# A change to a kernel

A Trainium2 kernel in Tile. Each change is traced through the code before it is run; then its result is given, and at the end why.

## The inputs

From the reference program:

~~~python
D_MODEL = 1024
BATCH = 1
SEQ = 128
DEPTH = 2
DEC_BATCH = 1
DEC_SEQ = 256
PAST_LEN = 128
GRID_W = 64
CHUNK = 128
MLSTM_HEADS = 4
MLSTM_HD = D_MODEL // (2 * MLSTM_HEADS)
MLSTM_W = MLSTM_HEADS * MLSTM_HD
N_GATE_COLS = 4 * MLSTM_HEADS
CONV_W = D_MODEL // 2
CONV_K = 31
CONV_PAD = CONV_K // 2
RET_HEADS = 4
RET_HD = D_MODEL // (2 * RET_HEADS)
RET_W = RET_HEADS * RET_HD
N_BRANCH = 3
FFN_HIDDEN = -(-8 * D_MODEL // (3 * 256)) * 256
ROPE_BASE = 10000.0
LN_EPS = 1e-5
DEEPNORM_ALPHA = (2.0 * DEPTH) ** 0.25
DEEPNORM_BETA = (8.0 * DEPTH) ** -0.25
IN_SIZES = (MLSTM_W, MLSTM_W, MLSTM_W, MLSTM_W, N_GATE_COLS, CONV_W, CONV_W,
            RET_W, RET_W, RET_W, RET_W, N_BRANCH * D_MODEL)
IN_WIDTH = sum(IN_SIZES)
kernel_name = 'hybrid_mlstm_conformer_retention_diffusion_step'
~~~

The reference program's inputs, by name, type and shape:

~~~text
x_prompt: float32 [1, 128, 1024]
x_sample: float32 [1, 256, 1024]
state_mlstm_C: float32 [1, 2, 2, 4, 128, 128]
state_mlstm_n: float32 [1, 2, 2, 4, 128]
state_mlstm_m: float32 [1, 2, 2, 4]
state_ret_S: float32 [1, 2, 2, 4, 128, 128]
c: float32 [1, 1024]
c_ctx: float32 [1024]
ada_w: float32 [2, 1024, 6144]
ada_b: float32 [2, 6144]
in_w: float32 [2, 1024, 8208]
mlstm_gate_b: float32 [2, 4, 4]
mlstm_norm_w: float32 [2, 512]
mlstm_out_w: float32 [2, 512, 1024]
conv_w: float32 [2, 31, 512]
conv_b: float32 [2, 512]
conv_ln_w: float32 [2, 512]
conv_ln_b: float32 [2, 512]
conv_out_w: float32 [2, 512, 1024]
ret_decay: float32 [2, 2, 4]
ret_norm_w: float32 [2, 512]
ret_out_w: float32 [2, 512, 1024]
out_w: float32 [2, 1024, 1024]
ln1_w: float32 [2, 1024]
ln1_b: float32 [2, 1024]
ln2_w: float32 [2, 1024]
ln2_b: float32 [2, 1024]
ffn_w13: float32 [2, 1024, 5632]
ffn_w2: float32 [2, 2816, 1024]
~~~

## The kernel

This version passes the check below. Parts that the changes do not touch are left out, as marked.

~~~python
from contextlib import ExitStack
import numpy as np
import concourse.bass as bass
import concourse.tile as tile
from concourse import mybir
from concourse._compat import with_exitstack
F32 = mybir.dt.float32
F32R = mybir.dt.float32r
AF = mybir.ActivationFunctionType
ALU = mybir.AluOpType
P = 128
D = 1024
KT = 8
T = 384
NT = 3
DEPTH = 2
NH = 4
W = 512
FF = 2816
KF = FF // P
CK = 31
PAD = 15
CW = 399
UW = 429
ALPHA = (2.0 * DEPTH) ** 0.25
KSC = 128.0 ** -0.5
EPS = 1e-5
BIG = 3.0e38
M6 = 11
WRAW = 3
WADA = 1
TAPS1, TAPS2 = 2.0, 4.5
FILL = 0.3
LEADN = 4
AORD = {(0, 0): ((1, 1, 0, 16),), (0, 1): ((0, 1),), (0, 4): ((1, 2, 0, 16),), (0, 5): ((0, 2),),
        (1, 3): ((1, 3, 0, 16),), (1, 5): ((0, 3),)}
URG = 200
AFF = 5
WHI = 5
WLO = 4
NB = {512: 3, 429: 4, T: 6, 256: 4, P: 4}
O_MQ, O_MK, O_MV, O_MO, O_MG = 0, 512, 1024, 1536, 2048
O_CA, O_CG = 2064, 2576
O_RQ, O_RK, O_RV, O_RG, O_GM = 3088, 3600, 4112, 4624, 5136
C_ID, C_SELM, C_UO = 0, 128, 130
C_OL, C_MF, C_MB, C_J = C_UO + 128, C_UO + 384, C_UO + 512, C_UO + 768
C_SEL = C_J + 4
C_DIST = C_SEL + 8
C_COS = C_DIST + T
C_SIN = C_COS + 256
C_S16 = C_SIN + 256
C_W = C_S16 + 16
def const_array():
    f = np.float32
    a = np.zeros((P, C_W), f)
    j = np.arange(P)[:, None]
# ... lines 57 to 83 left out
    for c in range(16):
        a[c, C_S16 + c] = 1
        a[16 + c, C_S16 + c] = 1
    return a
@with_exitstack
def tile_kernel(ctx: ExitStack, tc: tile.TileContext, a: dict, o: list):
    nc = tc.nc
    mm = nc.tensor.matmul
    tr = nc.tensor.transpose
    act = nc.scalar.activation
    tt = nc.vector.tensor_tensor
    ts_ = nc.vector.tensor_scalar
    stt = nc.vector.scalar_tensor_tensor
    y_prompt, y_sample, new_C, new_n, new_m, new_S = o
    ctx.enter_context(nc.allow_non_contiguous_dma(reason="small vectors and strided weight columns"))
    cst = ctx.enter_context(tc.tile_pool(name="cst", bufs=1))
    wp = ctx.enter_context(tc.tile_pool(name="wp", bufs=1))
    big = ctx.enter_context(tc.tile_pool(name="big", bufs=1))
    sm = ctx.enter_context(tc.tile_pool(name="sm", bufs=1))
    pp = ctx.enter_context(tc.tile_pool(name="pp", bufs=8, space=bass.MemoryType.PSUM))
    dr = ctx.enter_context(tc.tile_pool(name="dr", bufs=1, space=bass.MemoryType.DRAM))
    def psum(name="ps"):
        return pp.tile([P, 512], F32, tag="ps", name=name)
    def m6(shape=(P, 4, T), dt=F32, name="m6"):
        return big.tile(list(shape), dt, tag="m6", name=name, bufs=M6)
    def tmp(shape, tag, bufs=2, dt=F32):
        n = 1
        for v in shape[1:]:
            n *= v
        if n in NB and bufs != 1:
            return sm.tile(list(shape), dt, tag=f"w{n}", name=tag, bufs=NB[n])
        return sm.tile(list(shape), dt, tag=tag, name=tag, bufs=bufs)
    threads = []
    fillers = []
    dvq = []
    rate = {"fill": 0.0, "acc": 0.0, "taps": 0.0, "tacc": 0.0}
    def urgent():
        return tc.high_priority(offset=URG)
    def spawn(gen, delay=0):
        th = [delay, gen]
        threads.append(th)
        return th
    def step(th):
        try:
            th[0] = next(th[1]) or 0
        except StopIteration:
            threads.remove(th)
    def finish(th):
        while th in threads:
            step(th)
    def fill(n=1):
        for _ in range(min(n, len(fillers))):
            fillers.pop(0)()
    def taps(n):
        for _ in range(min(n, len(dvq))):
            dvq.pop(0)()
    def tick(w=1.0):
        for th in list(threads):
            if th[0] > 0:
                th[0] -= 1
            else:
                step(th)
        rate["acc"] += w * rate["fill"]
        while rate["acc"] >= 1.0:
            rate["acc"] -= 1.0
            fill()
        rate["tacc"] += w * rate["taps"]
        n = int(rate["tacc"])
        rate["tacc"] -= n
        taps(n)
    craw = cst.tile([P, 2, KT], F32, tag="craw", name="craw")
    nc.sync.dma_start(craw[:, 0, :], a["c_ctx"].rearrange("(k p) -> p k", p=P))
    nc.sync.dma_start(craw[:, 1, :], a["c"].rearrange("o (k p) -> p (o k)", p=P))
    cc = cst.tile([P, C_W], F32, tag="cc", name="cc")
    nc.sync.dma_start(cc[:, 0:C_UO], a["consts"][:, 0:C_UO])
    ident = cc[:, C_ID:C_ID + P]
    selm = cc[:, C_SELM:C_SELM + 2]
    UO = cc[:, C_UO:C_UO + P]
    OL = cc[:, C_OL:C_OL + 256]
    MF = cc[:, C_MF:C_MF + 256]
    MB = cc[:, C_MB:C_MB + 256]
    jcol = [cc[:, C_J + i:C_J + i + 1] for i in range(4)]
    dist = cc[:, C_DIST:C_DIST + T]
    cosE = cc[:, C_COS:C_COS + 256]
    sinE = cc[:, C_SIN:C_SIN + 256]
    sel16 = cc[0:32, C_S16:C_S16 + 16]
    x = [cst.tile([P, D], F32, tag=f"x{t}", name=f"x{t}") for t in range(NT)]
    cs = cst.tile([P, KT, 32], F32, tag="cs", name="cs")
    nc.vector.memset(cs, 0.0)
    for m in range(2):
        act(cs[:, :, m], craw[:, m, :], AF.Silu)
    half = cst.tile([P, 4], F32, tag="half", name="half")
    nc.gpsimd.memset(half, -0.5)
    def split(hi, lo, src):
        nc.scalar.copy(hi, src)
        tt(lo, src, hi.bitcast(F32), op=ALU.subtract)
    def wraw(src, nk=4):
        raw = wp.tile([P, 4, 512], F32, tag="wraw", name="wraw", bufs=WRAW)[:, 0:nk, :]
        nc.sync.dma_start(raw, src.rearrange("(k p) f -> p k f", p=P))
        return raw
    def whl(shape, *srcs):
        hi = wp.tile(shape, F32R, tag="whi", name="whi", bufs=WHI)
        lo = wp.tile(shape, F32R, tag="wlo", name="wlo", bufs=WLO)
        k = 0
        for src in srcs:
            n = src.shape[1]
            split(hi[:, k:k + n, :], lo[:, k:k + n, :], src)
            k += n
        return hi, lo
    def wrows(src, nk):
        out = []
        for k0 in range(0, nk, 4):
            n = min(4, nk - k0)
            raw = wraw(src[k0 * P:(k0 + n) * P, :], n)
            for k in range(0, n, 2):
                hi, lo = whl([P, 2, 512], raw[:, k:k + 2, :])
                out += [(hi[:, i, :], lo[:, i, :]) for i in range(2)]
        return out
    def wcols(src, nk, ncols):
        cw = 1024 // nk
        for c0 in range(0, ncols, 512):
            n = min(512, ncols - c0)
            raws = []
            for k in range(0, nk, 4):
                raw = wp.tile([P, 4, n], F32, tag="wraw", name="wraw", bufs=WRAW)
                nc.sync.dma_start(raw, src[k * P:(k + 4) * P, c0:c0 + n].rearrange("(k p) f -> p k f", p=P))
                raws.append(raw)
            for q0 in range(0, n, 2 * cw):
                parts = [whl([P, nk, cw], *[r[:, :, q:q + cw] for r in raws]) for q in range(q0, min(n, q0 + 2 * cw), cw)]
                for hi, lo in parts:
                    for j in range(0, cw, P):
                        yield [(hi[:, k, j:j + P], lo[:, k, j:j + P]) for k in range(nk)]
    def accum(out, pairs, first=True, last=True):
        n = len(pairs)
        for i, ((sh, sl), (vh, vl)) in enumerate(pairs):
            mm(out, sh, vh, start=(first and i == 0), stop=False)
            mm(out, sh, vl, start=False, stop=False)
            mm(out, sl, vh, start=False, stop=(last and i == n - 1))
    class Act:
        def __init__(self, nk, name):
            self.t = [(m6(dt=F32R, name=name + "h"), m6(dt=F32R, name=name + "l")) for _ in range((nk + 3) // 4)]
        def part(self, k, s=slice(0, T)):
            h, l_ = self.t[k // 4]
            return h[:, k % 4, s], l_[:, k % 4, s]
        def put(self, k, src):
            split(*self.part(k), src)
        def put4(self, q, t, src):
            s = slice(t * P, (t + 1) * P)
            h, l_ = self.t[q]
            split(h[:, :, s], l_[:, :, s], src)
    def colsA(src, ncols, ha, nk, evac, first=0):
        for j, w in enumerate(wcols(src, nk, ncols)):
            ps = psum()
            accum(ps[:, 0:T], [(w[k], ha.part(k)) for k in range(nk)])
            evac(ps[:, 0:T], first + j)
            tick(nk / KT)
    def tokB(ha, w, t, mid=None):
        ps = psum()
        s = slice(t * P, (t + 1) * P)
        pairs = [(ha.part(k, s), w[k]) for k in range(len(w))]
        if mid is None:
            accum(ps, pairs)
        else:
            n = len(w) * LEADN // 8
            accum(ps, pairs[:n], True, False)
            mid()
            accum(ps, pairs[n:], False, True)
        return ps
    def make_hT(ha, t, S, B):
        m = 0 if t == 0 else 1
        for q in range(2):
            ps = psum()
            for j in range(4):
                f = 4 * q + j
                tr(ps[:, j * P:(j + 1) * P], x[t][:, f * P:(f + 1) * P], ident)
            with urgent():
                hf = tmp((P, 4, P), "hf")
                for j in range(4):
                    f = 4 * q + j
                    act(hf[:, j, :], ps[:, j * P:(j + 1) * P], AF.Identity,
                        bias=B[:, f, m:m + 1], scale=S[:, f, m:m + 1])
                h, l_ = ha.t[q]
                s = slice(t * P, (t + 1) * P)
                nc.vector.tensor_copy(h[:, :, s], hf)
                tt(l_[:, :, s], hf, h[:, :, s].bitcast(F32), op=ALU.subtract)
    def rstd(out, var, shape):
        ve = tmp(shape, "rs_ve")
        ts_(ve, var, EPS, None, op0=ALU.add)
        nc.gpsimd.tensor_tensor(out, ve, half[:, 0:shape[1]], op=ALU.pow)
    def log_sigmoid(out, src, n):
        ab = tmp(n, "ls_ab", 1)
# ... lines 275 to 277 left out
        mn = tmp(n, "ls_mn", 1)
        ts_(mn, src, 0.0, None, op0=ALU.min)
        d = tmp(n, "ls_d", 1)
        ts_(d, e, 2.0, None, op0=ALU.add)
        r = tmp(n, "ls_r", 1)
        nc.vector.reciprocal(r, d)
        s = tmp(n, "ls_s", 1)
        tt(s, e, r, op=ALU.mult)
        s2 = tmp(n, "ls_s2", 1)
        tt(s2, s, s, op=ALU.mult)
        p = tmp(n, "ls_p0", 1)
        ts_(p, s2, 1.0 / 17.0, None, op0=ALU.mult)
        for i in range(7, 0, -1):
            q = tmp(n, f"ls_p{i % 2}", 1)
            stt(q, p, 1.0 / (2 * i + 1), s2, op0=ALU.add, op1=ALU.mult)
            p = q
        q = tmp(n, "ls_q", 1)
        stt(q, p, 1.0, s, op0=ALU.add, op1=ALU.mult)
        stt(out, q, -2.0, mn, op0=ALU.mult, op1=ALU.add)
    modT = [cst.tile([P, 3, 16, 2], F32, tag=f"modT{l}", name=f"modT{l}") for l in range(DEPTH)]
    gdr = [[[dr.tile([1, D], F32, tag=f"g{l}{s}{m}", name=f"g{l}{s}{m}") for m in range(2)] for s in range(2)]
           for l in range(DEPTH)]
    def mrows():
        rows = sm.tile([P, 512], F32, tag="mrows", name="mrows", bufs=1)
        nc.gpsimd.memset(rows, 0.0)
        return rows
    def ada_steps(l, b):
        st = {}
        def one(k):
            def go():
                if k == 0:
                    st["ps"] = psum("adaps")
                    rows = st["rows"] = mrows()
                    for m in range(2):
                        nc.sync.dma_start(rows[m::32],
                                          a["ada_b"][l, b * 2048:(b + 1) * 2048].rearrange("(g n) -> g n", n=512))
                wt = wp.tile([P, 2048], F32, tag="wada", name="wada", bufs=WADA)
                nc.sync.dma_start(wt, a["ada_w"][l, k * P:(k + 1) * P, b * 2048:(b + 1) * 2048])
                for g in range(4):
                    mm(st["ps"][32 * g:32 * g + 32, :], cs[:, k, :], wt[:, 512 * g:512 * g + 512],
                       start=(k == 0), stop=(k == KT - 1))
                if k == KT - 1:
                    rows = st["rows"]
                    tt(rows, st["ps"], rows, op=ALU.add)
                    if b > 0:
                        g0 = 0 if b == 1 else 2
                        for m in range(2):
                            for g in range(2):
                                r = 32 * (g0 + g) + m
                                nc.gpsimd.dma_start(gdr[l][b - 1][m][0:1, g * 512:(g + 1) * 512], rows[r:r + 1, :])
            return go
        def fin():
            ps = psum()
            for q in range(4):
                tr(ps[:, q * P:(q + 1) * P], st["rows"][:, q * P:(q + 1) * P], ident)
            nc.vector.tensor_copy(
                modT[l][:, b, :, :].rearrange("p (g q) m -> p q g m", q=4),
                ps.rearrange("p (q g r) -> p q g r", q=4, r=32)[:, :, :, 0:2])
        return [one(k) for k in range(KT)] + [fin]
    def mod_affine(shift, scale, w, b):
        S = tmp((P, KT, 2), "modS")
        ts_(S, scale, 1.0, None, op0=ALU.add)
        B = tmp((P, KT, 2), "modB")
        for m in range(2):
            tt(B[:, :, m], S[:, :, m], b, op=ALU.mult)
            tt(B[:, :, m], B[:, :, m], shift[:, :, m], op=ALU.add)
            tt(S[:, :, m], S[:, :, m], w, op=ALU.mult)
        return S, B
    def ln_consts(l, s):
        srcs = [gdr[l][s][m][0:1, :] for m in range(2)] + [a[f"ln{s + 1}_{nm}"][l:l + 1, :] for nm in ("w", "b")]
        tiles = [m6((P, 3, 512), name="lnc") for _ in range(3)]
        got = []
        for i in range(8):
            g = tiles[i // 3][:, i % 3, :]
            hf = i % 2
            nc.sync.dma_start(g, srcs[i // 2][:, hf * 512:(hf + 1) * 512].to_broadcast([P, 512]))
            got.append(g)
        return {(k, hf): got[2 * k + hf] for k in range(4) for hf in range(2)}
    bns = {}
    def resid(t, hf, ps, lc, first, stats):
        s = slice(hf * 512, (hf + 1) * 512)
        g = tmp((P, 512), "gmix")
        tt(g, ps, lc[0 if t == 0 else 1, hf], op=ALU.mult)
        if first:
            stt(x[t][:, s], x[t][:, s], ALPHA, g, op0=ALU.mult, op1=ALU.add)
        else:
            tt(x[t][:, s], x[t][:, s], g, op=ALU.add)
        if stats:
            if hf == 0:
                bns[t] = tmp((P, 2, 6), f"bn{t}", 1)
            nc.vector.bn_stats(bns[t][:, hf, :], x[t][:, s])
    def norm(t, lc=None):
        mv = tmp((P, 2), "mv")
        nc.vector.bn_aggr(mv, bns.pop(t))
        rs = tmp((P, 1), "rs")
        rstd(rs, mv[:, 1:2], (P, 1))
        for hf in range(2):
            v = x[t][:, hf * 512:(hf + 1) * 512]
            if lc is None:
                ts_(v, v, mv[:, 0:1], rs, op0=ALU.subtract, op1=ALU.mult)
            else:
                stt(v, v, mv[:, 0:1], lc[2, hf], op0=ALU.subtract, op1=ALU.mult)
                stt(v, v, rs, lc[3, hf], op0=ALU.mult, op1=ALU.add)
    def affines(lc):
        for t in range(NT):
            for hf in range(2):
                v = x[t][:, hf * 512:(hf + 1) * 512]
                tc.keep_in_program_order(tt(v, v, lc[2, hf], op=ALU.mult))
                tt(v, v, lc[3, hf], op=ALU.add)
                yield 0
    def proj(src, w, lc, first, final=False, after=None):
        nk = w.shape[0] // P
        late = []
        for hf in range(2):
            wl = wrows(w[:, hf * 512:(hf + 1) * 512], nk)
            for t in range(NT):
                ps = tokB(src, wl, t)
                if final and hf == 1:
                    with urgent():
                        resid(t, hf, ps, lc, first, final)
                        norm(t, lc if after is None else None)
                else:
                    resid(t, hf, ps, lc, first, final)
                if final and hf == 1:
                    if after is None:
                        put_out(t)
                    else:
                        late.append(t)
                        if len(late) > 1:
                            after(late.pop(0))
                tick()
        return lambda: [after(t) for t in late]
    def put_out(t):
        for hf in range(2):
            s = slice(hf * 512, (hf + 1) * 512)
            if t == 0:
                nc.sync.dma_start(y_prompt[0, :, s], x[0][:, s])
            else:
                nc.sync.dma_start(y_sample[0, (t - 1) * P:t * P, s], x[t][:, s])
    def pv(l, v, n):
        return pvec[:, l, v:v + n]
    def put_v(dst, e):
        return lambda ps, t: nc.scalar.copy(dst[:, t, :, 0:e], ps.rearrange("p (h e) -> p h e", e=e))
    def alloc_v():
        v1 = sm.tile([P, NT, NH, 129], F32, tag="v1", name="v1", bufs=1)
        nc.gpsimd.memset(v1[:, :, :, 128:129], 1.0)
        return v1
    def mixing(l, ha, v1, rv):
        inw = a["in_w"][l]
        C0 = sm.tile([P, 2, NH, 129], F32, tag="st", name="C0", bufs=1)
# ... lines 428 to 441 left out
        R = tmp((P, T), "R", 1)
        RM = tmp((P, T), "RM", 1, F32R)
# ... lines 444 to 446 left out
        def gates(ps):
            GG = m6((P, NT, 3, P), name="GG")
# ... lines 449 to 455 left out
            with urgent():
                nc.vector.tensor_copy(natG, pt[:, 0:48].rearrange("p (t c) -> p t c", c=16))
                gv = natG.rearrange("p t (d g h) -> p t d g h", d=2, g=2)
                X = tmp((P, NT, 2, NH), "X", 1)
# ... lines 460 to 497 left out
        def scores(kT, qT, h):
            b1, b2 = psum("sc1"), psum("sc2")
            mm(b1[:, 0:P], kT[:, h, 0:P], qT[:, h, 0:P], start=True, stop=True)
            mm(b1[:, P:T], kT[:, h, P:256], qT[:, h, P:T], start=True, stop=True)
            mm(b2[:, 0:256], kT[:, h, 256:T], qT[:, h, P:T], start=True, stop=True)
            return b1, b2
        def knat(kT):
            ps = psum()
            for h in range(NH):
                tr(ps[:, h * P:(h + 1) * P], kT[:, h, 0:P], ident)
            kn = sm.tile([P, NH, P], F32, tag="kn", name="kn", bufs=1)
            nc.scalar.copy(kn, ps.rearrange("p (h e) -> p h e", e=P))
            return kn
        def headnorm(src, dst, h):
            mvv = tmp((P, NT, 2), "hmv")
            for t in range(NT):
                bn = tmp((P, 6), "hbn")
                nc.vector.bn_stats(bn, src[t])
                nc.vector.bn_aggr(mvv[:, t, :], bn)
            rs = tmp((P, NT), "hrs")
            rstd(rs, mvv[:, :, 1], (P, NT))
            nb = tmp((P, NT), "hnb")
            stt(nb, mvv[:, :, 0], -1.0, rs, op0=ALU.mult, op1=ALU.mult)
            for t in range(NT):
                act(dst[:, t, h, :], src[t], AF.Identity, bias=nb[:, t:t + 1], scale=rs[:, t:t + 1])
# ... lines 523 to 596 left out
        def rheads():
            hcN = m6((P, NT, NH, P), name="hcN")
            hc.append(hcN)
            S0 = sm.tile([P, 2, NH, P], F32, tag="st", name="S0", bufs=1)
# ... lines 601 to 612 left out
            for h in range(NH):
# ... lines 614 to 642 left out
                ob = psum("rvo")
                mm(ob[:, 0:P], pa[:, 0:P], rv[:, 0, h, :], start=True, stop=True)
                for i in range(2):
                    s = slice(P + i * P, 256 + i * P)
                    mm(ob[:, s], pa[:, P + i * P:256 + i * P], rv[:, 1, h, :], start=True, stop=False)
                    mm(ob[:, s], pb[:, i * P:(i + 1) * P], rv[:, 2, h, :], start=False, stop=False)
                    mm(ob[:, s], qx[0][:, i * P:(i + 1) * P], S0[:, 0, h, :], start=False, stop=False)
                    mm(ob[:, s], qx[1][:, i * P:(i + 1) * P], S0[:, 1, h, :], start=False, stop=True)
                sn = psum("snew")
                for d in range(2):
                    mm(sn[:, d * P:(d + 1) * P], kws[d], rv[:, 0, h, :], start=True, stop=True)
                cns = tmp((P, 2, P), "cns", 1)
                nc.scalar.copy(cns, sn[:, 0:256].rearrange("p (d e) -> p d e", e=P))
                nc.gpsimd.dma_start(new_S[0, l, :, h].rearrange("d p e -> p d e"), cns)
                headnorm([ob[:, t * P:(t + 1) * P] for t in range(NT)], hcN, h)
        def roped(dst, sc):
            def go(ps, j):
                xs = tmp((P, T), "ropex")
                act(xs[:, P:T], ps[:, P:T], AF.Copy, scale=sc)
                act(dst[:, j, 0:P], ps[:, 0:P], AF.Copy, scale=sc)
                sh = tmp((P, 256), "ropes")
                nc.vector.stream_shuffle(sh, xs[:, P:T], [i ^ 1 for i in range(32)])
                tt(sh, sh, sinE, op=ALU.mult)
                tt(dst[:, j, P:T], xs[:, P:T], cosE, op=ALU.mult)
                tt(dst[:, j, P:T], dst[:, j, P:T], sh, op=ALU.add)
            return go
        def put_sig(ps, j):
            act(xc[:, j, :], ps, AF.Sigmoid)
        def put_u(ps, j):
            s_ = xc[:, j, :]
            u = tmp((P, UW), "u")
            nc.gpsimd.memset(u, 0.0)
            tt(u[:, PAD:PAD + P], ps[:, 0:P], s_[:, 0:P], op=ALU.mult)
            tt(u[:, 2 * PAD + P:2 * PAD + T], ps[:, P:T], s_[:, P:T], op=ALU.mult)
            st = {}
            def tap(k):
                def go():
                    wk = cwt[:, l, 4 * k + j:4 * k + j + 1]
                    if k == 0:
                        st["a"] = tmp((P, UW), "cacc")
                        ts_(st["a"][:, 0:CW], u[:, 0:CW], wk, pv(l, V_CB + j, 1), op0=ALU.mult, op1=ALU.add)
                    elif k < CK - 1:
                        ac = st["a"][:, 0:CW]
                        tc.keep_in_program_order(stt(ac, u[:, k:k + CW], wk, ac, op0=ALU.mult, op1=ALU.add))
                    else:
                        for o0, o1, n in ((0, 0, P), (P, P + PAD, 256)):
                            stt(xc[:, j, o0:o0 + n], u[:, k + o1:k + o1 + n], wk, st["a"][:, o1:o1 + n],
                                op0=ALU.mult, op1=ALU.add)
                return go
            dvq.extend(tap(k) for k in range(CK))
        def put_mo(ps, j):
            act(moT[:, j, :], ps, AF.Sigmoid)
        def put_rg(ps, j):
            s_ = tmp((P, T), "sig")
            act(s_, ps, AF.Sigmoid)
            tt(rgT[:, j, :], ps, s_, op=ALU.mult)
        def gated(src, gT, vec, A_):
            for h in range(NH):
                ps = psum()
                for t in range(NT):
                    tr(ps[:, t * P:(t + 1) * P], src[:, t, h, :], ident)
                f = tmp((P, T), "gf")
                stt(f, ps[:, 0:T], pv(l, vec + h, 1), gT[:, h, :], op0=ALU.mult, op1=ALU.mult)
                A_.put(h, f)
                yield 0
        wg = tmp((P, KT, 16), "wg")
        nc.sync.dma_start(wg, inw[:, O_MG:O_MG + 16].rearrange("(k p) f -> p k f", p=P))
        wgr = tmp((P, KT, 32), "wgr", 2, F32R)
        split(wgr[:, :, 0:16], wgr[:, :, 16:32], wg)
        ps = psum()
        for k in range(KT):
            for i in range(2):
                mm(ps[0:32, 0:T], wgr[:, k, :], ha.part(k)[i], start=(k == 0 and i == 0), stop=(k == KT - 1 and i == 1))
        thG = spawn(gates(ps[0:32, 0:T]))
        tick()
        mqT, mkT = m6(name="mqT"), m6(name="mkT")
        colsA(inw[:, O_MQ:O_MQ + W], W, ha, KT, lambda p_, j: nc.scalar.copy(mqT[:, j, :], p_))
        colsA(inw[:, O_MK:O_MK + W], W, ha, KT, lambda p_, j: act(mkT[:, j, :], p_, AF.Copy, scale=KSC))
        finish(thG)
        haN = m6((P, NT, NH, P), name="haN")
        rqT, rkT = m6(name="rqT"), m6(name="rkT")
        hc = []
        def heads():
            yield from mheads()
            yield from rheads()
        thH = spawn(heads())
        colsA(inw[:, O_RQ:O_RQ + W], W, ha, KT, roped(rqT, 1.0))
        colsA(inw[:, O_RK:O_RK + W], W, ha, KT, roped(rkT, KSC))
        xc = m6((P, NH, T), name="xc")
        rate["taps"] = TAPS1
        colsA(inw[:, O_CG:O_CG + W], W, ha, KT, put_sig)
        colsA(inw[:, O_CA:O_CA + W], W, ha, KT, put_u)
        moT = m6(name="moT")
        colsA(inw[:, O_MO:O_MO + W], W, ha, KT, put_mo)
        hA = Act(4, "hA")
        thA = spawn(gated(haN, moT, V_MN, hA))
        rgT = m6(name="rgT")
        colsA(inw[:, O_RG:O_RG + W], W, ha, KT, put_rg)
        finish(thA)
        finish(thH)
        rate["taps"] = TAPS2
        hC = Act(4, "hC")
        thC = spawn(gated(hc[0], rgT, V_RN, hC))
        mg = [m6(name="mg0"), m6(name="mg1")]
        def branch(br, ow, src, first, ready):
            for c0 in range(0, D, 512):
                g0 = O_GM + br * D + c0
                sg = []
                def put_g(p_, j):
                    s_ = tmp((P, T), "sig")
                    act(s_, p_, AF.Sigmoid)
                    sg.append(s_)
                def put_y(p_, j):
                    f = c0 // P + j
                    dst = mg[f // 4][:, f % 4, :]
                    if first:
                        tt(dst, p_, sg[j], op=ALU.mult)
                    else:
                        tt(sg[j], p_, sg[j], op=ALU.mult)
                        tt(dst, dst, sg[j], op=ALU.add)
                colsA(inw[:, g0:g0 + 512], 512, ha, KT, put_g)
                ready()
                colsA(a[ow][l][:, c0:c0 + 512], 512, src, 4, put_y)
        def conv_norm():
            taps(1000)
            xn = m6((P, NT, 512), name="xn")
            for t in range(NT):
                ps = psum()
                for j in range(NH):
                    tr(ps[:, j * P:(j + 1) * P], xc[:, j, t * P:(t + 1) * P], ident)
                bn = tmp((P, 6), "hbn")
                nc.vector.bn_stats(bn, ps)
                mv = tmp((P, 2), "mv")
                nc.vector.bn_aggr(mv, bn)
                rs = tmp((P, 1), "rs")
                rstd(rs, mv[:, 1:2], (P, 1))
                ts_(xn[:, t, :], ps, mv[:, 0:1], rs, op0=ALU.subtract, op1=ALU.mult)
            yield 1
            for j in range(NH):
                ps = psum()
                for t in range(NT):
                    tr(ps[:, t * P:(t + 1) * P], xn[:, t, j * P:(j + 1) * P], ident)
                f = tmp((P, T), "gf")
                act(f, ps[:, 0:T], AF.Silu, scale=pv(l, V_CLW + j, 1), bias=pv(l, V_CLB + j, 1))
                hB.put(j, f)
        branch(0, "mlstm_out_w", hA, True, lambda: None)
        finish(thC)
        branch(2, "ret_out_w", hC, False, lambda: None)
        hB = Act(4, "hB")
        thB = spawn(conv_norm())
        branch(1, "conv_out_w", hB, False, lambda: finish(thB))
        rate["taps"] = 0
        mA = Act(8, "mA")
        for f in range(KT):
            mA.put(f, mg[f // 4][:, f % 4, :])
        return mA
    def ffn_in(l, h2, k0, n, lead=None):
        fA = Act(n, "fA")
        w = a["ffn_w13"][l]
        c0 = k0 * P
        if lead is not None:
            sgB = []
            wl = wrows(w[:, FF + c0:FF + c0 + 512], KT)
            for t in range(NT):
                ps = tokB(h2, wl, t, lead if t == NT - 2 else None)
                s_ = tmp((P, 512), "sgB")
                act(s_, ps, AF.Silu)
                sgB.append(s_)
                tick()
            wl = wrows(w[:, c0:c0 + 512], KT)
            def turn(t):
                ps = psum()
                for j in range(4):
                    tr(ps[:, j * P:(j + 1) * P], sgB[t][:, j * P:(j + 1) * P], ident)
                fA.put4(0, t, ps.rearrange("p (j c) -> p j c", c=P))
            for t in range(NT):
                ps = tokB(h2, wl, t)
                tt(sgB[t], ps, sgB[t], op=ALU.mult)
                if t:
                    turn(t - 1)
                tick()
            late = [lambda: turn(NT - 1)]
            c0 += 512
        else:
            late = []
        for c1 in range(c0, (k0 + n) * P, 256):
            sg = {}
            def put_g(ps, j):
                sg[j] = tmp((P, T), "sig")
                act(sg[j], ps, AF.Silu)
            def put_a(ps, j):
                f = tmp((P, T), "gf")
                tt(f, ps, sg[j], op=ALU.mult)
                fA.put(j, f)
            colsA(w[:, FF + c1:FF + c1 + 256], 256, h2, KT, put_g, c1 // P - k0)
            for f in late:
                f()
            late = []
            colsA(w[:, c1:c1 + 256], 256, h2, KT, put_a, c1 // P - k0)
        return fA
    ha = Act(KT, "h1")
    inw = a["in_w"][0]
    S = tmp((P, KT, 2), "modS")
    B = tmp((P, KT, 2), "modB")
    v1 = alloc_v()
    def ada_load(q):
        tiles = [m6((P, 6, 256), name="adaq") for _ in range(3)]
# ... lines 850 to 854 left out
        rows = tiles[2][:, 4:6, :].rearrange("p a n -> p (a n)")
# ... lines 856 to 865 left out
    for f in range(KT):
        ps = psum()
# ... lines 868 to 872 left out
        else:
            nc.vector.tensor_copy(dst, ps[:, 0:T])
    def ada_part(q, u0, u1, st={}):
        tiles, rows = aq[q]
        if u0 == 0:
            st["ps"] = psum("adaps")
        ps = st["ps"]
        for u in range(u0, u1):
            s, k = divmod(u, 8)
            g = k % 4
            mm(ps[32 * g:32 * g + 32, s * 256:(s + 1) * 256], cs[:, k, :], tiles[u // 6][:, u % 6, :],
               start=(k < 4), stop=(k >= 4))
        if u1 == 16:
            tt(rows, ps, rows, op=ALU.add)
    def ada_mod(q):
        rows = aq[q][1]
        pm = psum("modps")
        for i in range(4):
            mm(pm[:, 2 * i:2 * i + 2], rows[:, i * P:(i + 1) * P], selm, start=True, stop=True)
        nc.vector.tensor_copy(B[:, 2 * q:2 * q + 2, :].rearrange("p f m -> p (f m)"), pm[:, 0:4])
        ts_(S[:, 2 * q:2 * q + 2, :].rearrange("p f m -> p (f m)"), pm[:, 4:8], 1.0, None, op0=ALU.add)
        for f in (2 * q, 2 * q + 1):
            hf = tmp((P, T), "hfs")
            src = xT[f // 4][:, f % 4, :]
            for m, s in ((0, slice(0, P)), (1, slice(P, T))):
                act(hf[:, s], src[:, s], AF.Identity, bias=B[:, f, m:m + 1], scale=S[:, f, m:m + 1])
            h, l_ = ha.part(f)
            nc.vector.tensor_copy(h, hf)
            tt(l_, hf, h.bitcast(F32), op=ALU.subtract)
    ada_part(0, 0, 16)
# ... lines 903 to 905 left out
    def load_v(h):
        for i, off in enumerate((O_MV, O_RV)):
            raws[h, i] = wraw(inw[h * 512:h * 512 + 512, off:off + 512])
    for q in range(4):
        if q == 0:
# ... lines 911 to 917 left out
        for i in range(2):
            k0 = (2 * q) % 4
            hi, lo = whl([P, 2, 512], raws[q // 2, i][:, k0:k0 + 2, :])
            for t in range(NT):
                if q == 0:
                    vacc[i, t] = psum("vacc")
                accum(vacc[i, t], [(ha.part(2 * q + k, slice(t * P, (t + 1) * P)), (hi[:, k, :], lo[:, k, :]))
                                   for k in range(2)], q == 0, q == 3)
                for fn, *args in AORD.get((q, n), ()):
                    (ada_part if fn else ada_mod)(*args)
                n += 1
    rv = m6((P, NT, NH, P), name="rv")
    for i, dst in enumerate((v1, rv)):
        for t in range(NT):
            put_v(dst, P)(vacc[i, t], t)
    nc.sync.dma_start(cc[:, C_UO:C_W], a["consts"][:, C_UO:C_W])
    sel = cst.tile([P, 8], F32R, tag="sel", name="sel")
    nc.scalar.copy(sel, cc[:, C_SEL:C_SEL + 8])
    rd = cst.tile([P, 16], F32, tag="rd", name="rd")
    nc.sync.dma_start(rd, a["ret_decay"].rearrange("l d h -> (l d h)").partition_broadcast(P))
    lg = cst.tile([P, 16], F32, tag="lg", name="lg")
    pvec = cst.tile([P, DEPTH, P], F32, tag="pvec", name="pvec")
    cwt = cst.tile([P, DEPTH, P], F32, tag="cwt", name="cwt")
    V_MN, V_CB, V_CLW, V_CLB, V_RN, V_L1W, V_L1B, V_L2W, V_L2B = 0, 4, 8, 12, 16, 20, 28, 36, 44
    def vectors():
        log_sigmoid(lg, rd, (P, 16))
        for l in range(DEPTH):
            vr = tmp((P, P), "vr")
            nc.gpsimd.memset(vr, 0.0)
            for r0, nm, n in ((V_MN, "mlstm_norm_w", 4), (V_CB, "conv_b", 4), (V_CLW, "conv_ln_w", 4),
                              (V_CLB, "conv_ln_b", 4), (V_RN, "ret_norm_w", 4), (V_L1W, "ln1_w", 8),
                              (V_L1B, "ln1_b", 8), (V_L2W, "ln2_w", 8), (V_L2B, "ln2_b", 8)):
                nc.sync.dma_start(vr[r0:r0 + n, :], a[nm][l].rearrange("(n p) -> n p", p=P))
            cr = tmp((P, P), "vr")
            nc.gpsimd.memset(cr, 0.0)
            nc.sync.dma_start(cr[0:124, :], a["conv_w"][l].rearrange("k (n p) -> (k n) p", p=P))
            yield 1
            ps = psum()
            tr(ps[:, 0:P], vr, ident)
            tr(ps[:, P:256], cr, ident)
            nc.vector.tensor_copy(pvec[:, l, :], ps[:, 0:P])
            nc.vector.tensor_copy(cwt[:, l, :], ps[:, P:256])
    spawn(vectors())
    fillers += ada_steps(0, 1) + ada_steps(0, 2) + ada_steps(1, 0) + ada_steps(1, 1) + ada_steps(1, 2)
    rate["fill"] = FILL
    aff = []
    for l in range(DEPTH):
        mA = mixing(l, ha, v1, rv)
        while l == 0 and len(fillers) > 27:
            fill()
        while aff:
            finish(aff.pop())
        S2, B2 = mod_affine(modT[l][:, 1, 8:16, :], modT[l][:, 2, 0:8, :], pv(l, V_L1W, 8), pv(l, V_L1B, 8))
        h2 = Act(KT, "h2")
        lc = ln_consts(l, 0)
        def after1(t):
            make_hT(h2, t, S2, B2)
            if t == NT - 1:
                aff.append(spawn(affines(lc), AFF))
        lead = proj(mA, a["out_w"][l], lc, True, True, after1)
        lc2 = None
        for k0, n in ((0, 8), (8, 6), (14, 8)):
            fA = ffn_in(l, h2, k0, n, lead if k0 == 0 else None)
            if lc2 is None:
                lc2 = ln_consts(l, 1)
            w2 = a["ffn_w2"][l, k0 * P:(k0 + n) * P, :]
            while aff:
                finish(aff.pop())
            if k0 + n < KF:
                proj(fA, w2, lc2, k0 == 0)
            elif l + 1 < DEPTH:
                while len(fillers) > 18:
                    fill()
                S1, B1 = mod_affine(modT[l + 1][:, 0, 0:8, :], modT[l + 1][:, 0, 8:16, :],
                                    pv(l, V_L2W, 8), pv(l, V_L2B, 8))
                ha = Act(KT, "h1")
                def after2(t):
                    make_hT(ha, t, S1, B1)
                    if t == NT - 1:
                        aff.append(spawn(affines(lc2), AFF))
                lead2 = proj(fA, w2, lc2, False, True, after2)
                v1 = alloc_v()
                rv = m6((P, NT, NH, P), name="rv")
                for off, dst in ((O_MV, v1), (O_RV, rv)):
                    wl = wrows(a["in_w"][l + 1][:, off:off + 512], KT)
                    for t in range(NT):
                        put_v(dst, P)(tokB(ha, wl, t, lead2 if t == NT - 2 and off == O_MV else None), t)
                        tick()
            else:
                proj(fA, w2, lc2, False, True)
_INS = ['x_prompt', 'x_sample', 'state_mlstm_C', 'state_mlstm_n', 'state_mlstm_m', 'state_ret_S', 'c', 'c_ctx',
        'ada_w', 'ada_b', 'in_w', 'mlstm_gate_b', 'mlstm_norm_w', 'mlstm_out_w', 'conv_w', 'conv_b', 'conv_ln_w',
        'conv_ln_b', 'conv_out_w', 'ret_decay', 'ret_norm_w', 'ret_out_w', 'out_w', 'ln1_w', 'ln1_b', 'ln2_w',
        'ln2_b', 'ffn_w13', 'ffn_w2']
_OUTS = [(1, 128, 1024), (1, 256, 1024), (1, 2, 2, 4, 128, 128), (1, 2, 2, 4, 128), (1, 2, 2, 4), (1, 2, 2, 4, 128, 128)]
def kernel(**inputs):
    import concourse.bacc as _bacc
# ... lines 1015 to 1017 left out
    for name in _INS:
        v = np.ascontiguousarray(inputs[name])
        arrays[f"in_{name}_dram"] = v
        args[name] = nc.dram_tensor(f"in_{name}_dram", v.shape, mybir.dt.from_np(v.dtype), kind="ExternalInput").ap()
    v = const_array()
    arrays["consts_dram"] = v
    args["consts"] = nc.dram_tensor("consts_dram", v.shape, F32, kind="ExternalInput").ap()
    outs = [nc.dram_tensor(f"out_{i}_dram", s, F32, kind="ExternalOutput").ap() for i, s in enumerate(_OUTS)]
    with tile.TileContext(nc) as tc:
        tile_kernel(tc, args, outs)
    r = _run(nc, [arrays], core_ids=[0])
    return tuple(r.results[0][f"out_{i}_dram"] for i in range(len(_OUTS)))
~~~

## The check

Each version is built for the chip and then run in the instruction-level simulator with its race detector on. The run must end, and the outputs must be finite and agree with the reference within bounds. A version can fail by a data race, a semaphore race, a deadlock, NaN or inf, wrong values, a read of memory that it has not written, or a refusal by the build. The simulator fills memory that was never written with NaN and refuses most reads of bytes that still belong to an earlier tile. Tile gives a tile its slot at its first write; tiles of one tag take their slots in the order in which the code first writes them, while other ready work may be reordered; a deadlock over slots is found when the kernel is built.

## Change 1, to the kernel above

~~~diff
--- before.py
+++ after.py
@@ -28,8 +28,9 @@
 BIG = 3.0e38
 M6 = 11
 WRAW = 3
-WADA = 1
-TAPS1, TAPS2 = 2.0, 4.5
+WADA = 2
+ADV = 0.7
+TAPS1, TAPS2 = 2.6, 3.2
 FILL = 0.3
 LEADN = 4
 AORD = {(0, 0): ((1, 1, 0, 16),), (0, 1): ((0, 1),), (0, 4): ((1, 2, 0, 16),), (0, 5): ((0, 2),),
@@ -116,7 +117,8 @@
     threads = []
     fillers = []
     dvq = []
-    rate = {"fill": 0.0, "acc": 0.0, "taps": 0.0, "tacc": 0.0}
+    adq = []
+    rate = {"fill": 0.0, "acc": 0.0, "taps": 0.0, "tacc": 0.0, "ada": 0.0, "aacc": 0.0}
     def urgent():
         return tc.high_priority(offset=URG)
     def spawn(gen, delay=0):
@@ -151,6 +153,11 @@
         n = int(rate["tacc"])
         rate["tacc"] -= n
         taps(n)
+        rate["aacc"] += w * rate["ada"]
+        while rate["aacc"] >= 1.0:
+            rate["aacc"] -= 1.0
+            if adq:
+                adq.pop(0)()
     craw = cst.tile([P, 2, KT], F32, tag="craw", name="craw")
     nc.sync.dma_start(craw[:, 0, :], a["c_ctx"].rearrange("(k p) -> p k", p=P))
     nc.sync.dma_start(craw[:, 1, :], a["c"].rearrange("o (k p) -> p (o k)", p=P))
@@ -172,6 +179,10 @@
     nc.vector.memset(cs, 0.0)
     for m in range(2):
         act(cs[:, :, m], craw[:, m, :], AF.Silu)
+    one2 = cst.tile([P, 2, 32], F32, tag="one2", name="one2")
+    nc.vector.memset(one2, 0.0)
+    for m in range(2):
+        nc.vector.memset(one2[:, m, m:m + 1], 1.0)
     half = cst.tile([P, 4], F32, tag="half", name="half")
     nc.gpsimd.memset(half, -0.5)
     def split(hi, lo, src):
@@ -311,11 +322,14 @@
                     for m in range(2):
                         nc.sync.dma_start(rows[m::32],
                                           a["ada_b"][l, b * 2048:(b + 1) * 2048].rearrange("(g n) -> g n", n=512))
-                wt = wp.tile([P, 2048], F32, tag="wada", name="wada", bufs=WADA)
-                nc.sync.dma_start(wt, a["ada_w"][l, k * P:(k + 1) * P, b * 2048:(b + 1) * 2048])
+                wts = []
+                for i in range(2):
+                    wt = wp.tile([P, 1024], F32, tag="wada", name="wada", bufs=WADA)
+                    c0 = b * 2048 + i * 1024
+                    nc.sync.dma_start(wt, a["ada_w"][l, k * P:(k + 1) * P, c0:c0 + 1024])
+                    wts += [wt[:, 0:512], wt[:, 512:1024]]
                 for g in range(4):
-                    mm(st["ps"][32 * g:32 * g + 32, :], cs[:, k, :], wt[:, 512 * g:512 * g + 512],
-                       start=(k == 0), stop=(k == KT - 1))
+                    mm(st["ps"][32 * g:32 * g + 32, :], cs[:, k, :], wts[g], start=(k == 0), stop=(k == KT - 1))
                 if k == KT - 1:
                     rows = st["rows"]
                     tt(rows, st["ps"], rows, op=ALU.add)
@@ -334,6 +348,69 @@
                 modT[l][:, b, :, :].rearrange("p (g q) m -> p q g m", q=4),
                 ps.rearrange("p (q g r) -> p q g r", q=4, r=32)[:, :, :, 0:2])
         return [one(k) for k in range(KT)] + [fin]
+    def ada_vector(l, bs):
+        units = [(b, g, k) for b in bs for g in range(4) for k in range(0, KT, 2)]
+        wts, acc, st = {}, {}, {}
+        def load(i):
+            if i < len(units):
+                b, g, k = units[i]
+                c0 = b * 2048 + g * 512
+                wts[i] = wp.tile([P, 2, 512], F32, tag="wada", name="wadv", bufs=WADA)
+                nc.sync.dma_start(wts[i], a["ada_w"][l, k * P:(k + 2) * P, c0:c0 + 512].rearrange(
+                    "(k p) f -> p k f", p=P))
+        def close(b, g):
+            ac = acc.pop((b, g))
+            if g == 0:
+                st["ps"] = psum("adaps")
+            for m in range(2):
+                for q in range(4):
+                    mm(st["ps"][32 * q:32 * q + 32, g * P:(g + 1) * P], one2[:, m, :], ac[:, m, q * P:(q + 1) * P],
+                       start=(m == 0), stop=(m == 1))
+            if g < 3:
+                return
+            rows = mrows()
+            for m in range(2):
+                nc.sync.dma_start(rows[m::32].rearrange("q (g c) -> q g c", c=P),
+                                  a["ada_b"][l, b * 2048:(b + 1) * 2048].rearrange("(g q c) -> q g c", q=4, c=P))
+            tt(rows, st["ps"], rows, op=ALU.add)
+            if b > 0:
+                g0 = 0 if b == 1 else 2
+                for m in range(2):
+                    for q in range(4):
+                        r = 32 * q + m
+                        nc.gpsimd.dma_start(
+                            gdr[l][b - 1][m].rearrange("o (g q c) -> o q g c", q=4, c=P)[:, q],
+                            rows[r:r + 1, g0 * P:(g0 + 2) * P].rearrange("o (g c) -> o g c", c=P))
+            def fin():
+                ps = psum()
+                for i in range(4):
+                    tr(ps[:, i * P:(i + 1) * P], rows[:, i * P:(i + 1) * P], ident)
+                nc.vector.tensor_copy(
+                    modT[l][:, b, :, :].rearrange("p (g q) m -> p g q m", q=4),
+                    ps.rearrange("p (g q r) -> p g q r", g=4, r=32)[:, :, :, 0:2])
+            adq.insert(2, fin)
+        def one(i):
+            b, g, k = units[i]
+            def go():
+                if i == 0:
+                    load(0)
+                load(i + 1)
+                if k == 0:
+                    acc[b, g] = sm.tile([P, 2, 512], F32, tag=("st", "v1")[g % 2], name="adacc", bufs=1)
+                ac = acc[b, g]
+                wt = wts.pop(i)
+                for kk in range(2):
+                    for m in range(2):
+                        c_ = cs[:, k + kk, m:m + 1]
+                        if k + kk == 0:
+                            ts_(ac[:, m, :], wt[:, kk, :], c_, None, op0=ALU.mult)
+                        else:
+                            stt(ac[:, m, :], wt[:, kk, :], c_, ac[:, m, :], op0=ALU.mult, op1=ALU.add)
+                if k == 2 and i >= 4:
+                    close(*units[i - 4][0:2])
+            return go
+        adq.extend(one(i) for i in range(len(units)))
+        adq.extend([lambda: None, lambda: close(*units[-1][0:2]), lambda: None, lambda: None])
     def mod_affine(shift, scale, w, b):
         S = tmp((P, KT, 2), "modS")
         ts_(S, scale, 1.0, None, op0=ALU.add)
@@ -720,18 +797,24 @@
         colsA(inw[:, O_MK:O_MK + W], W, ha, KT, lambda p_, j: act(mkT[:, j, :], p_, AF.Copy, scale=KSC))
         finish(thG)
         haN = m6((P, NT, NH, P), name="haN")
-        rqT, rkT = m6(name="rqT"), m6(name="rkT")
-        hc = []
+        hc, got = [], []
         def heads():
             yield from mheads()
+            while not got:
+                yield 0
             yield from rheads()
         thH = spawn(heads())
-        colsA(inw[:, O_RQ:O_RQ + W], W, ha, KT, roped(rqT, 1.0))
-        colsA(inw[:, O_RK:O_RK + W], W, ha, KT, roped(rkT, KSC))
         xc = m6((P, NH, T), name="xc")
         rate["taps"] = TAPS1
         colsA(inw[:, O_CG:O_CG + W], W, ha, KT, put_sig)
         colsA(inw[:, O_CA:O_CA + W], W, ha, KT, put_u)
+        rqT, rkT = m6(name="rqT"), m6(name="rkT")
+        colsA(inw[:, O_RK:O_RK + W], W, ha, KT, roped(rkT, KSC))
+        put_q = roped(rqT, 1.0)
+        def put_q0(ps, j):
+            put_q(ps, j)
+            got.append(j)
+        colsA(inw[:, O_RQ:O_RQ + W], W, ha, KT, put_q0)
         moT = m6(name="moT")
         colsA(inw[:, O_MO:O_MO + W], W, ha, KT, put_mo)
         hA = Act(4, "hA")
@@ -958,13 +1041,15 @@
             nc.vector.tensor_copy(pvec[:, l, :], ps[:, 0:P])
             nc.vector.tensor_copy(cwt[:, l, :], ps[:, P:256])
     spawn(vectors())
-    fillers += ada_steps(0, 1) + ada_steps(0, 2) + ada_steps(1, 0) + ada_steps(1, 1) + ada_steps(1, 2)
+    fillers += ada_steps(0, 1) + ada_steps(0, 2)
     rate["fill"] = FILL
     aff = []
     for l in range(DEPTH):
         mA = mixing(l, ha, v1, rv)
-        while l == 0 and len(fillers) > 27:
+        while l == 0 and fillers:
             fill()
+        if l == 0:
+            rate["fill"] = 0.0
         while aff:
             finish(aff.pop())
         S2, B2 = mod_affine(modT[l][:, 1, 8:16, :], modT[l][:, 2, 0:8, :], pv(l, V_L1W, 8), pv(l, V_L1B, 8))
@@ -975,9 +1060,13 @@
             if t == NT - 1:
                 aff.append(spawn(affines(lc), AFF))
         lead = proj(mA, a["out_w"][l], lc, True, True, after1)
+        if l == 0:
+            ada_vector(1, (0, 1))
         lc2 = None
         for k0, n in ((0, 8), (8, 6), (14, 8)):
             fA = ffn_in(l, h2, k0, n, lead if k0 == 0 else None)
+            if l == 0:
+                rate["ada"] = ADV
             if lc2 is None:
                 lc2 = ln_consts(l, 1)
             w2 = a["ffn_w2"][l, k0 * P:(k0 + n) * P, :]
@@ -986,8 +1075,10 @@
             if k0 + n < KF:
                 proj(fA, w2, lc2, k0 == 0)
             elif l + 1 < DEPTH:
-                while len(fillers) > 18:
-                    fill()
+                while adq:
+                    adq.pop(0)()
+                fillers += ada_steps(1, 2)
+                rate["fill"] = FILL
                 S1, B1 = mod_affine(modT[l + 1][:, 0, 0:8, :], modT[l + 1][:, 0, 8:16, :],
                                     pv(l, V_L2W, 8), pv(l, V_L2B, 8))
                 ha = Act(KT, "h1")
~~~

### Trace

1. Diff hunks.
 - Constants: `WADA` 1→2, `ADV` added, `TAPS1`/`TAPS2` changed.
 - `adq`, two rate entries, and a third queue in `tick`.
 - `one2`, [P,2,32] F32, in `cst`.
 - `ada_steps`: two [P,1024] tiles replace one [P,2048], tag "wada".
 - `ada_vector`: tags "wada", "st", "v1", "mrows", "ps"; writes `gdr`, `modT`.
 - `mixing`: CG and CA now precede RK and RQ; `heads` waits on `got`.
 - Driver: only 18 fillers at first; layer 1 blocks 0 and 1 go to `ada_vector`, block 2 back to `ada_steps`.

2. Is every `ada_steps` slice still loaded? `c0 = b * 2048 + i * 1024`, and `wts` receives columns 0, 512 of each half, so `wts[g]` covers 512g..512g+511, as before. Two tiles are live per step and there are two slots; the next step's first load waits for the first tile's two matmuls, which need nothing later. "wada" takes 2×4096 = 8192 bytes, the old 1×8192.

3. Space. `one2` adds 256 bytes. The printed tags come to: m6 67584, wraw 24576, wada 8192, whi 20480, wlo 16384, x 12288, cc 7288, cs 1024, modT 768, pvec and cwt 2048, the shared w-tags 28368, v1 6192, st 4128, mrows 2048, kn 2048, R and RM 3072, cns 1024: 207512 bytes. The Trainium skill's SBUF page puts usable space near 208 KiB, 212992 bytes. Tiles in left-out lines (`natG`, `X`, `mheads` temporaries) prevent a full total. 256 bytes is small, but the margin is unproven.

4. `ada_vector` loads. `units` has 2×4×4 = 32 entries. Trip 0 loads 0 and 1 and uses 0. Trip 1 loads 2, which takes the slot of 0 once its DVE reads end, and uses 1. Trip 17 loads 18 and uses 17. Trip 31 calls `load(32)`, stopped by `if i < len(units)`. Shape [P,2,512] is 4096 bytes, equal to the other users of the tag.

5. Accumulators. "st" holds C0 at 2×4×129×4 = 4128 bytes, "v1" 6192; adacc needs 4096. Does an accumulator get its slot back in time? Group 0 uses st, trips 0–3; group 1 uses v1, trips 4–7; trip 5 has k = 2 and closes `units[1]`, group 0. Group 2 takes st at trip 8, after that close. Trip 29 closes (1,2); the second of the four lambdas appended after the trips closes (1,3). Before the first trip, S0 and the layer 0 `v1` have their last reads emitted by `finish(thH)`. `alloc_v()` for layer 1 and the next C0 come after `while adq`. No cycle there.

6. Arithmetic. With k+kk = 0, `ts_` writes `ac[:, m, :]` for both m, so no unwritten byte is read; later `stt` adds in place on the identical range. The scalar `cs[:, k + kk, m:m + 1]` is [P,1] F32, legal on VectorE, and weight row (k+kk)·128+p matches it. Both SBUF tensors begin at partition 0.

7. `close` in PSUM. Output row m of quadrant q, columns gP.., gets the partition sum, since `one2[:, m, m:m + 1]` is 1 and the rest zero. m is the outer loop: q = 0..3 with start, then q = 0..3 without. Does one start erase another's sum? The Trainium skill's PSUM page says the clear covers one bank × the quadrants written, so quadrant 1's start leaves quadrant 0's bits set. A start at g = 1 clears bits of the finished g = 0 columns but not their data, and nothing adds there again. After g = 3 all 128×512 elements have been written, so `tt(rows, st["ps"], rows, ...)` meets no unwritten word. One tensor input is PSUM, which is allowed.

8. Layout. rows[32q+m, gP+c] corresponds to column 512g+128q+c. The bias view "(g q c) -> q g c" gives the same. `fin` transposes chunk g, so ps[c, gP+32q+m] goes to modT index 4g+q: right. For b = 1, g0 = 0, gdr offset is 512g+128q+c for g = 0, 1: the original first 1024 columns. Both DMA sides are [1,2,128].

9. Lifetime of `rows` and the deferred `fin`. `close(0,3)` runs in trip 17; `fin` inserted at 2 runs after trips 18 and 19. The next `mrows()` is trip-end `close(1,3)`. There the two remaining empty lambdas precede `fin`; the drain loop runs all. `st["ps"]` is newly taken in `close(1,0)`, trip 21. One bank is held over several ticks out of eight, and its completion needs only weights, DVE and PE work.

10. Are `modT` and `gdr` ready for layer 1? S1 reads block 0 after `while adq`. Layer 1's `ln_consts(1, 0)` reads gdr from block 1, also closed. Block 2 (`modT` for S2, gdr for `ln_consts(1, 1)`) depends on nine fillers at 0.3. Ticks: 6 for V, 1, 32 for eight `colsA` calls, 36 weighted in the branches: 75×0.3 exceeds 22. All nine are emitted first. In layer 0, `while l == 0 and fillers` drains all 18, the same two blocks as before.

11. Moved reads: does `rheads` read rqT or rkT too early? RK's four columns are complete before RQ, so whole-K uses such as `knat` find rkT. `got` is filled after `put_q(ps, 0)`, and the following `tick` is the earliest that can enter `rheads`. Later heads need q columns 1, 2, 3, one per tick. Lines 614–642 of the head loop are left out, so yields per head cannot be counted; at least one per head makes head h run no earlier than column h. The closures rqT and rkT are assigned before `got` can be filled.

12. m6 slots. Live: ha 4, rv 1, mqT, mkT, haN = 8 (GG is done with at `finish(thG)`); xc makes 9, rkT (written before rqT) 10, and rqT is eleventh, in the last of the 11 slots. `mheads` has had twelve ticks of steps by then. The old order put xc eleventh after eight ticks. Next come hcN, moT, rgT, hA. rgT needs rqT, rkT or rv released; `rheads` cannot start before the thirteenth tick, which leaves at most eight ticks before RG. Could `sig` and `gf` tiles (six slots of w384) block a late `rheads`? Only if it takes many more steps; its yields and those of `mheads` are unseen. No cycle is shown.

13. Taps. Sequence u0, cacc0, u1, u2, u3 in four slots: u3 waits for tap chain 0, which of these tiles uses only u0 and cacc0. CG then CA was already the order, so only the rate differs; `taps(1000)` in `conv_norm` empties the queue before xc is read. With rate 2.6, RK and RQ mix taps with `roped`, whose DVE operations use other tiles.

14. Weighing. The new mathematics, masks and views agree, and accumulator rotation closes at the `k == 2` close. The riskiest new access is `rheads` reading rqT column by column, closed by `got.append(j)` after `put_q(ps, j)` as far as printed. What remains is a slot deadlock around rqT/rgT, or tight space; neither follows from a printed line. The forecast is a pass.

Verdict before the run: it passes the check (chance of passing: 77 in 100).

### Result

The version passed the check. It also gave the right result on a Trainium2 chip.

## Why change 1 passed

A near version deadlocked:

~~~text
DeadlockException: Deadlock detected!
Tile mrows_6121 (needed by I-6122, InstMemset from kernel.py::313) is waiting for a slot of tag 'mrows' (without tag= or offset=, a tile's tag is its name) of pool 'sm' (bufs=1); all of that tag's slots are held by mrows_4016.
Tile adacc_6612 (needed by I-6613, InstTensorScalarPtr from kernel.py::406) is waiting for a slot of tag 'st' of pool 'sm' (bufs=1); all of that tag's slots are held by adacc_6075.
Tile wadv_6662 (needed by I-6663, InstDMACopy from kernel.py::359) is waiting for a slot of tag 'wada' of pool 'wp' (bufs=2); all of that tag's slots are held by wadv_6534, wadv_6610.
[cut]
~~~

From that version to this one (the hunks that bear on the fault; 3 others are left out):

~~~diff
--- before.py
+++ after.py
@@ -1036,10 +1042,10 @@
             nc.vector.tensor_copy(cwt[:, l, :], ps[:, P:256])
     spawn(vectors())
-    fillers += ada_steps(0, 1) + ada_steps(0, 2) + ada_steps(1, 2)
+    fillers += ada_steps(0, 1) + ada_steps(0, 2)
     rate["fill"] = FILL
     aff = []
     for l in range(DEPTH):
         mA = mixing(l, ha, v1, rv)
-        while l == 0 and len(fillers) > 9:
+        while l == 0 and fillers:
             fill()
         if l == 0:
@@ -1072,4 +1078,5 @@
                 while adq:
                     adq.pop(0)()
+                fillers += ada_steps(1, 2)
                 rate["fill"] = FILL
                 S1, B1 = mod_affine(modT[l + 1][:, 0, 0:8, :], modT[l + 1][:, 0, 8:16, :],
~~~

The easiest place to break was the single `mrows` slot, shared by `ada_steps` and `close`.

In the near version `ada_steps(1, 2)` sits in `fillers` from the start, 27 entries. Layer 0's `mixing` gives 1 + 32 + 36 = 69 weighted ticks; 69 × 0.3 asks for 20 fills. That is the 18 of blocks 1 and 2, plus k = 0 and k = 1 of block (1, 2). Seven remain, so `while l == 0 and len(fillers) > 9` does nothing, and filling then stops. The k = 0 step has already called `mrows()`; its `rows` is last read by a `fin` emitted only after `while adq`.

In that queue `close(0, 3)` calls `mrows()` again: tile `mrows_6121`, waiting on `mrows_4016` (the parked rows: the two earlier blocks had their `fin` emitted by then). Likely the blocked rows stop that block's `fin` from first-writing its PSUM tile, later tiles of that tag queue behind it, and the `adacc` and `wadv` waits follow.

This version queues only 18 fillers, all finished before `ada_vector`, and places `fillers += ada_steps(1, 2)` after `while adq`, so the two users of the slot never interleave. The deciding rule, slots handed out in order of first writes, is the one stated with the check; the message shows the slot still held and the wait for it.

The trace in hindsight. Step 10 came nearest: it noted the drained 18 and block 2's late return, but never tied them to `mrows`. Step 9 followed `mrows()` only between the two closes, not against `ada_steps`.

False: step 10, "`while l == 0 and fillers` drains all 18": layer 0's ticks ask for 20, so the loop finds the queue empty. Step 9, "its completion needs only weights, DVE and PE work": the bank's last read, `tt(rows, st["ps"], rows, op=ALU.add)`, also needs the `mrows` slot, its memset and the bias DMA, and that slot is where the near version stuck. Step 10's count of 75 ticks is short, though its conclusion holds: the final `proj` adds 6 ticks, making 81 and 24.3. Step 3, "The printed tags come to": the list omits printed tags such as `craw`, 64 bytes.

Steps 11 and 12 rested on left-out yields of `mheads` and `rheads`, and step 3 on unseen tiles; the pass settles the space and the slot order around `rqT` and `rgT`.

To carry over. When work on a one-slot tag is split over queued steps and a second queue uses that tag, count how many steps the tick rate really pops, and check that no step leaves the slot held while the other queue is drained.
